# A change to a kernel

A Trainium2 kernel in raw Bass. Each change is traced through the code before it is run; then its result is given, and at the end why.

## The inputs

From the reference program:

~~~python
D_MODEL = 1024
BATCH = 1
SEQ = 256
DEPTH = 2
MEM_LEN = 256
GROUP_WIDTH = D_MODEL // 2
D_MIX = 3 * GROUP_WIDTH
MOBA_HEAD_DIM = 64
MOBA_HEADS = GROUP_WIDTH // MOBA_HEAD_DIM
MOBA_BLOCK = 256
MOBA_TOPK = 3
MOBA_Q_CHUNK = 16
HGRN_HEAD_DIM = 128
HGRN_HEADS = GROUP_WIDTH // HGRN_HEAD_DIM
HGRN_CHUNK = 64
MEM_HEAD_DIM = 128
MEM_HEADS = GROUP_WIDTH // MEM_HEAD_DIM
ROPE_THETA = 500000.0
ROPE_DIM = MOBA_HEAD_DIM // 4
NORM_EPS = 1e-6
IN_COLS = 3 * GROUP_WIDTH + 3 * GROUP_WIDTH + GROUP_WIDTH + D_MIX
CHUNK = 64
RMS_EPS = 1e-6
DN_HEADS = 4
DN_DK = 128
DN_DV = 128
DN_CONV = 4
DN_QKV = 2 * DN_HEADS * DN_DK + DN_HEADS * DN_DV
DN_VAL = DN_HEADS * DN_DV
RET_HEADS = 4
RET_DK = 128
RET_DV = 128
RET_QK = RET_HEADS * RET_DK
RET_VAL = RET_HEADS * RET_DV
ROPE_BASE = 10000.0
GN_EPS = 1e-5
POOL_WINDOWS = (2, 4, 8, 16)
POOL_GROUPS = 4
POOL_GROUP = 128
POOL_WIDTH = POOL_GROUPS * POOL_GROUP
N_BRANCH = 3
D_FF = -(-8 * D_MODEL // (3 * 256)) * 256
def setup_inputs(seed=0):
    out = dict(first_inputs(seed))
    for name, value in second_inputs(seed + 1).items():
        if name != "x":
            out[name + "_2"] = value
    return out
def setup_inputs(seed=0):
    import zlib
    import numpy as np
    out = dict(_drawn_inputs(seed))
    spreads = {}
    factors = {'moba_q_norm': 8.0,
     'moba_k_norm': 8.0,
     'hgrn_o_norm': 3.495,
     'mem_norm_g': 8.0,
     'mem_q_norm': 8.0,
     'mem_k_norm': 8.0,
     'hgrn_lb_logits': 3.122,
     'dn_out_norm_2': 3.759,
     'ret_out_norm_2': 3.28}
    for name, (base, spread) in spreads.items():
        noise = np.random.default_rng([zlib.crc32(name.encode()), seed]).standard_normal(out[name].shape)
        drawn = base * np.exp(spread * noise) if base else spread * noise
        out[name] = __import__('jax').numpy.asarray(drawn.astype(out[name].dtype))
    for name, factor in factors.items():
        out[name] = (out[name] * factor).astype(out[name].dtype)
    return out
~~~

## The kernel

This version passes the check below. Parts that the changes do not touch are left out, as marked.

~~~python
import numpy as np
import concourse.bass as bass
from concourse import mybir
import collections
from contextlib import ExitStack
P = 128
S = 256
TT = S // P
D = 1024
KD = D // P
DEPTH = 2
G = D // 2
MEM = 256
F32_COLS = 512
NH_A, DH_A = 8, 64
NH = 4
# ... lines 17 to 30 left out
CONST_AT = {}
_at = 0
for _n, _w in CONST_WIDTHS:
    CONST_AT[_n] = (_at, _w)
    _at += _w
CONST_COLS = _at
# ... lines 37 to 44 left out
def shape_constants():
# ... lines 46 to 50 left out
    upper = (i[:, None] <= i[None, :])
# ... lines 52 to 141 left out
SPLIT = SPLIT_A | RING_MIX | {f"B{l}.{g}" for l in range(DEPTH) for g in ["M0", "M1"] + [f"F{j}" for j in range(FF_G)] + ["E0", "E1"]}
# ... lines 143 to 167 left out
def mixer_program(nc, w, out):
    F = mybir.dt.float32
    FR = mybir.dt.float32r
# ... lines 171 to 174 left out
    with ctx:
        def sb(name, shape, dt=F):
            return ctx.enter_context(nc.sbuf_tensor(name, shape, dt))
        def sem(name):
            return ctx.enter_context(nc.semaphore(name))
        wt = sb("wt", [P, SLOTS, UNIT_K, F32_COLS])
        wt_byte = nc.sbuf_base - 4 * SLOTS * UNIT_K * F32_COLS
        ARENA = 38400
        arena = sb("arena", [P, ARENA])
        arena_byte = nc.sbuf_base - 4 * ARENA
        x = sb("x", [P, TT, D])
        hT = sb("hT", [P, TT, KD, P])
        hT_byte = nc.sbuf_base - 4 * TT * KD * P
        const = sb("const", [P, CONST_COLS])
        const_byte = nc.sbuf_base - 4 * CONST_COLS
        assert (const_byte - arena_byte) % (4 * LINE) == 0
        cols = sb("cols", [P, COL_A_ROWS + COL_B_ROWS])
        rot = sb("rot", [P, 2, 4, ROT])
        pos = sb("pos", [P, TT], mybir.dt.int32)
        small = sb("small", [P, 512])
        rs_in = sb("rs_in", [P, 40])
        rs_out = sb("rs_out", [P, 40])
        minus_half = sb("minus_half", [P, 32])
        g_qk = sb("g_qk", [P, DEPTH, 2, DH_A])
        a_log = sb("a_log", [P, DEPTH, NH])
# ... lines 200 to 205 stand in the diff
        ident, upper, ones = C("ident"), C("upper"), C("ones")
        level = C("level").rearrange("p (n i) -> p n i", n=len(LEVELS))
        band = C("band").rearrange("p (g b t) -> p g b t", g=4, b=3)
        early_turns = C("causal")[:, P:3 * P]
        upper_lower = const[:, CONST_AT["upper"][0]:CONST_AT["upper"][0] + 4 * P].rearrange("p (t i) -> p t i", t=2)[:, :, 0:P]
        lower = upper_lower[:, 1]
        assert CONST_AT["causal"][0] == CONST_AT["upper"][0] + 2 * P
        decay_c = C("ret_decay").rearrange("p (b h t) -> p b h t", b=2, h=NH)
        def region(at, *shape):
            n = int(np.prod(shape))
            assert at + n <= ARENA
            v = arena[:, at:at + n]
            if len(shape) == 1:
                return v
            names = "abcd"[:len(shape)]
            return v.rearrange(f"p ({' '.join(names)}) -> p {' '.join(names)}",
                               **{c: s for c, s in zip(names[:-1], shape[:-1])})
# ... lines 223 to 256 left out
        b_ml, b_kb, b_kt, b_wt, b_ss, b_vn, b_qd, b_eg = (take(1024), take(1024), take(512), take(512), take(512),
                                                          take(1024), take(512), take(512))
        b_rst, b_gr, b_gm, b_mh = take(1536), take(512), take(1024), take(1024)
        b_tmp, b_mx, b_pw, b_gf = take(1024), take(1024), take(512), take(1024)
        b_turn = take(512)
        assert at <= ARENA, at
        xT3, cT3 = region(b_x, 12, S), region(b_c, 12, S)
        conv = region(b_x, 12, S)
        kT, decT, atT = region(b_x + 1024, TT, NH, P), region(b_x + 2048, TT, NH, P), region(b_c + 2048, TT, NH, P)
# ... lines 266 to 272 stand in the diff
        ktl, wT_, ss_ = region(b_kt, NH, P), region(b_wt, NH, P), region(b_ss, NH, P)
        vn, qd, eg = region(b_vn, TT, NH, P), region(b_qd, NH, P), region(b_eg, NH, P)
        rst, rst_late = region(R2["K"], 2, NH, P), region(R2["Q"], NH, P)
        mx, t8 = region(R2["Q"], 4, S), region(R2["RK"], 8, P)
        g_mp, g_fp = region(b_e + 2048, D), region(b_gf, D)
        pw = region(b_pw, 4, P)
        late_turns = region(b_turn, 4 * P)
        def turn(n):
            v = early_turns[:, (n - 1) * P:n * P] if n < 3 else late_turns[:, (n - 3) * P:(n - 2) * P]
            return v[:, None, :].to_broadcast([P, NH, P])
        xs2 = region(b_e, TT, D)
        sq2 = region(b_e, 2048)
        sg = region(b_tmp, 2, 2, S)
# ... lines 286 to 291 stand in the diff
        mix_hi = [part(f"mix_hi{i}", [b_rst, b_gm][i], UNIT_K, F32_COLS) for i in range(MIX_HI)]
        mix_hT_hi = part("mix_hT_hi", b_tmp, TT, KD, P)
        mix_hT_rest = nc.alloc_sbuf_tensor_at("mix_hT_rest", [P, TT, KD, P], FR, offset=hT_byte)
        first_hi = [part("first_hi0", a_hi, UNIT_K, F32_COLS),
                    nc.alloc_sbuf_tensor_at("first_hi1", [P, UNIT_K, F32_COLS], FR, offset=const_byte + 4 * CONST_AT["cos"][0])]
        assert CONST_AT["ret_decay"][0] - CONST_AT["cos"][0] == UNIT_K * F32_COLS
        out_hi = [part(f"out_hi{i}", at_, UNIT_K, F32_COLS) for i, at_ in enumerate((a_qs, a_km))]
        mem_hi, mem_rest = part("mem_hi", a_PT, TT, KD, P), part("mem_rest", a_memT, TT, KD, P)
        first_hT_hi = part("first_hT_hi", R1["QH"], TT, KD, P)
        final_hi = part("final_hi", R1["QH"], UNIT_K, F32_COLS)
# ... lines 302 to 307 stand in the diff
        mres = region(R2["Q"], TT, D)
        po_hi, po_rest = part("po_hi", R2["K"], 4, S), part("po_rest", R2["PU"], 4, S)
        ret_hi, ret_rest = part("ret_hi", R2["RV"], TT, 4, P), part("ret_rest", R2["RQ"], TT, 4, P)
        dn_hi, dn_rest = part("dn_hi", R2["RG"], TT, 4, P), part("dn_rest", R2["Q"], TT, 4, P)
        sum_hi = [part(f"sum_hi{j}", R2[f"G{4 + j}"], TT, 4, P) for j in range(2)]
        sum_rest = [part(f"sum_rest{j}", R2[f"G{2 + j}"], TT, 4, P) for j in range(2)]
        staged_at = {"B0.RQ": (a_memh, a_memT), "B1.RQ": (R2["V"], R2["RQ"]), "B0.F0": (R2["RV"], R2["PU"]), "B1.F0": (R2["RV"], R2["PU"])}
        staged_raw = {at_: region(at_, UNIT_K, F32_COLS) for ats in staged_at.values() for at_ in ats}
        staged_rest = {at_: part(f"staged_rest{at_}", at_, UNIT_K, F32_COLS) for at_ in staged_raw}
# ... lines 317 to 326 left out
        gp = ctx.enter_context(nc.psum_tensor("gp", [P, 4, F32_COLS], F))
        mp = ctx.enter_context(nc.psum_tensor("mp", [P, 4, F32_COLS], F))
        loaded = {n: sem("loaded_" + n) for n in ("ident", "const", "const2", "gain0", "rows", "rows_b", "x", "mem0", "mem1", "gain1", "early", "late", "ba", "flips", "lower", "masks")}
# ... lines 330 to 342 left out
        def sig(name):
            if name not in named:
                named[name] = sem(name)
            return named[name]
# ... lines 347 to 350 left out
        def bank(step, *dims):
            v = mp[:, STEP_NO[step] % 4]
            if len(dims) == 2:
                n = dims[0] * dims[1]
                return v[:, 0:n].rearrange("p (a b) -> p a b", a=dims[0])
            return v[:, 0:dims[0]] if dims else v
# ... lines 357 to 455 left out
        def _(sp):
            sp.dma_start(const[:, 0:P], w["shape_constants"][:, 0:P]).then_inc(loaded["ident"], 16)
            for t in range(TT):
                sp.dma_start(region(a_S, TT, D)[:, t], w["mem"][0, t * P:(t + 1) * P, :]).then_inc(loaded[f"mem{t}"], 16)
# ... lines 460 to 462 left out
            for u in range(1, len(UNITS)):
                if u == 2:
                    sp.dma_start(x[:, :, :], w["x"][0].rearrange("(t p) d -> p t d", p=P)).then_inc(loaded["x"], 16)
                    for name, src in (("norm_g", "norm_g"), ("mix_pre", "mix_pre_norm_2"), ("ffn_pre", "ffn_pre_norm_2"),
                                      ("lb", "hgrn_lb_logits"), ("pool_scale", "pool_scale_2")):
                        r0, k = COL_A[name]
                        sp.dma_start(small[r0:r0 + DEPTH * k, 0:P], w[src].rearrange("l (k p) -> (l k) p", p=P)).then_inc(loaded["rows"], 16)
                    sp.dma_start(small[0:TAP_ROWS, P:2 * P], w["dn_conv_2"].rearrange("l w (k p) -> (l w k) p", p=P)).then_inc(loaded["rows_b"], 16)
                    for name, src in (("ret_g", "ret_out_norm_2"), ("do_g", "dn_out_norm_2"), ("mq_g", "mem_q_norm"), ("mk_g", "mem_k_norm"),
                                      ("ho_g", "hgrn_o_norm")):
                        r0, k = COL_B[name]
                        sp.dma_start(small[r0:r0 + DEPTH * k, P:2 * P], w[src].rearrange("l (k p) -> (l k) p", p=P)).then_inc(loaded["rows_b"], 16)
                if u == SLOTS + 1:
                    for c0, c1 in ((P, CONST_AT["cos"][0]), (CONST_AT["ret_decay"][0], CONST_AT["inv_freq"][0])):
                        sp.dma_start(const[:, c0:c1], w["shape_constants"][:, c0:c1]).then_inc(loaded["const"], 16)
                    c0 = LATER_AT["lower"][0]
                    sp.dma_start(flips, w["shape_constants"][:, c0:c0 + 2 * P]).then_inc(loaded["flips"], 16)
                    sp.dma_start(pos[:, :], w["positions"][0].rearrange("(t p) -> p t", p=P), allow_slow_non_contiguous=True).then_inc(loaded["gain1"], 16)
                    sp.dma_start(C("inv_freq"), w["shape_constants"][:, CONST_AT["inv_freq"][0]:CONST_COLS]).then_inc(loaded["gain1"], 16)
                    for l in range(DEPTH):
                        for dst, src in ((g_qk[:, l, 0], "moba_q_norm"), (g_qk[:, l, 1], "moba_k_norm"), (a_log[:, l], "dn_A_log_2"),
                                         (dt_bias[:, l], "dn_dt_bias_2")):
                            sp.dma_start(dst, w[src][l:l + 1].to_broadcast([P, dst.shape[1]])).then_inc(loaded["gain1"], 16)
                        sp.dma_start(w_ba[:, l], w["w_in_2"][l, :, BA_COL:BA_COL + 8].rearrange("(k p) n -> p k n", p=P)).then_inc(loaded["ba"], 16)
                if u in STAGED_UNITS:
# ... lines 488 to 494 left out
                    else:
                        sp.wait_ge(w_used, halves_until(last_unit(f"B{l - 1}.F{FF_G - 1}")))
                elif RING_AT[u] >= SLOTS:
                    sp.wait_ge(w_used, halves_until(RING_UNITS[RING_AT[u] - SLOTS]))
                if u == last_unit(f"A{DEPTH - 1}.O1") + SLOTS + 2:
                    c0 = LATER_AT["lower"][0]
                    sp.dma_start(lower, w["shape_constants"][:, c0:c0 + P]).then_inc(loaded["lower"], 16)
                if u == last_unit(f"A{DEPTH - 1}.O1") + 2 * SLOTS + 3:
                    c0 = LATER_AT["turn"][0]
                    for dst, c1 in ((early_turns, c0), (late_turns, c0 + 2 * P)):
                        sp.dma_start(dst, w["shape_constants"][:, c1:c1 + dst.shape[1]]).then_inc(loaded["masks"], 16)
                if u == last_unit(f"A{DEPTH - 1}.O1") + 2 * SLOTS + 2:
                    c0, c1 = CONST_AT["cos"][0], CONST_AT["ret_decay"][0]
                    sp.dma_start(const[:, c0:c1], w["shape_constants"][:, c0:c1]).then_inc(loaded["const2"], 16)
# ... lines 509 to 515 left out
        def _(pe):
            state = {"unit": 0, "step": 0}
            def begin(step, *waits):
                n = STEP_NO[step]
                assert n == state["step"], (step, STEPS[state["step"]])
                state["step"] += 1
                if n >= 4:
                    pe.wait_ge(step_read[n % 4], n // 4)
                for wait in waits:
                    pe.wait_ge(*wait)
            def end(ins):
                ins.then_inc(step_done, 1)
            def transposes(step, tiles, *waits):
                begin(step, *waits)
                for j, tile in enumerate(tiles):
                    last = nc.tensor.transpose(bank(step)[:, P * j:P * j + P], tile, ident)
                end(last)
            def split_part(n, t_range, tile_ready=None, terms=(0, 1, 2)):
# ... lines 534 to 542 left out
                if group in BY_COLUMN:
                    h_hi, h_rest = columns_of(group)
                    for k in range(k1, k1 + nk):
                        for c in range(4):
                            o = group_bank(group, c // 2)[:, S * (c % 2):S * (c % 2) + S]
                            for i, (a, b) in enumerate(((hi, h_hi), (hi, h_rest), (rest, h_hi))):
                                last = nc.tensor.matmul(o, a[:, k, P * c:P * c + P], b[:, :, k0 + k, :],
                                                        start=(k0 + k == 0 and c % 2 == 0 and i == 0),
                                                        stop=(k0 + k == KD - 1 and i == 2), skip_group_check=True)
                else:
                    for t in t_range:
                        if tile_ready is not None:
                            pe.wait_ge(*tile_ready(t))
                        for k in range(k1, k1 + nk):
                            kk = k0 + k
                            s_hi, s_rest = rows_of(group, kk, t)
                            for i in terms:
                                a, b = ((s_hi, hi), (s_hi, rest), (s_rest, hi))[i]
                                last = nc.tensor.matmul(group_bank(group, t), a, b[:, k, :],
# ... lines 562 to 575 left out
            def split_tail(count, between={}, signal=True, banks_of=None, rows=None):
                first = state["unit"]
                state["unit"] += count
                for t in range(TT):
                    for u in range(first, first + count):
# ... lines 581 to 594 left out
                        for n in range(parts_until(u - 1), parts_until(u)):
                            if (t, u - first, "halfway") in between and n > parts_until(u - 1):
                                between[t, u - first, "halfway"]()
                            last = split_part(n, (t,), terms=(2,) if rounded_first else (0, 1, 2))
                            if t == TT - 1:
                                last.then_inc(w_used, 1)
                        if t == 0 and signal and GROUPS[g][0][3:] in ("M0", "O0") and u == last_unit(GROUPS[g][0]):
                            last.then_inc(sig("first_half"), 1)
                    if t == 0 and signal:
                        last.then_inc(sig("first_tile"), 1)
# ... lines 605 to 629 left out
            pe.wait_ge(loaded["ident"], 16)
# ... lines 631 to 652 left out
            for l in range(DEPTH):
# ... lines 654 to 669 left out
                def hg_quad(step, keys, queries):
                    for h in range(NH):
                        last = nc.tensor.matmul(bank(step)[:, P * h:P * h + P], keys(h), queries(h), start=True, stop=True)
# ... lines 673 to 691 left out
                def mem_scores():
                    for h in range(NH):
                        begin(s(f"ms{h}"), read_out(s("kmT0")), read_out(s("kmT1")), read_out(s("qmT0")), read_out(s("qmT1")))
                        for t in range(TT):
                            last = nc.tensor.matmul(bank(s(f"ms{h}"), TT, MEM)[:, t, :].rearrange("p (a b) -> p a b", a=TT),
# ... lines 697 to 701 left out
                def mem_values():
                    for t in range(TT):
                        begin(s(f"om{t}"), *[read_out(s(f"mpt{h}")) for h in range(4)])
                        pe.wait_ge(group_read[GROUP_NO[s("VM")] % 2], GROUP_NO[s("VM")] // 2 + 1)
                        for h in range(NH):
                            for st in range(TT):
                                last = nc.tensor.matmul(bank(s(f"om{t}"))[:, P * h:P * h + P], mprT[:, h, 2 * t + st, :],
                                                        reg("A", "VM")[:, st, P * h:P * h + P], start=(st == 0), stop=(st == 1))
                        end(last)
                def hg_values():
                    for t in range(TT):
                        begin(s(f"hgo{t}"), read_out(s("hg0_0")), read_out(s("hg0_1")), read_out(s("hg8")), read_out(s("ihr")))
                        for h in range(NH):
# ... lines 715 to 717 left out
                            last = nc.tensor.matmul(o, hst[:, t, h, :], reg("A", "IH")[:, t, P * h:P * h + P], start=(t == 0), stop=True)
# ... lines 719 to 723 left out
                def attn_values():
                    for t in range(TT):
                        begin(s(f"oa{t}"), *[read_out(s(f"pt{h}")) for h in range(4, 8)])
                        pe.wait_ge(group_read[GROUP_NO[s("VA")] % 2], GROUP_NO[s("VA")] // 2 + 1)
                        for h in range(8):
                            for st in range(t + 1):
                                last = nc.tensor.matmul(bank(s(f"oa{t}"))[:, DH_A * h:DH_A * (h + 1)],
# ... lines 731 to 785 left out
            for l in range(DEPTH):
# ... lines 787 to 791 left out
                begin(s("ba"), (sig("ba_split"), 1))
                for k in range(KD):
                    for i, h_part in enumerate((mix_hT_hi, mix_hT_rest)):
                        last = nc.tensor.matmul(bank(s("ba"), TT, P)[0:16], w_ba_parts[:, l, k, :], h_part[:, :, k, :],
                                                start=(k == 0 and i == 0), stop=(k == KD - 1 and i == 1))
                end(last)
                split_units(s("Q"), 1)
                begin(s("bat"), read_out(s("ba")))
                for t in range(TT):
                    last = nc.tensor.transpose(bank(s("bat"))[:, 16 * t:16 * t + 16], ba_rows[0:16, P * t:P * t + P], ident[0:16, 0:16])
                end(last)
                split_units(s("Q"), 1)
                split_units(s("K"), 1)
                begin(s("cg"), (sig("gates_ready"), l + 1), (loaded["lower"], 16))
                gcol = small[:, 0:8]
                nc.tensor.matmul(bank(s("cg"))[:, 0:4], upper, gcol[:, 0:4], start=True, stop=True)
# ... lines 808 to 816 stand in the diff
                split_units(s("RV"), 2)
                split_units(s("PU"), 1)
                for j in range(3):
                    for t in range(TT):
                        transposes(s(f"bT{j}{t}"), [conv[:, 4 * j + q, t * P:t * P + P] for q in range(4)],
                                   (sig("conv_done"), 3 * l + j + 1))
                split_units(s("PU"), 1)
                split_units(s("RG"), 1)
# ... lines 825 to 827 left out
                for n in ("mm", "at"):
                    for t in range(TT):
                        begin(s(f"{n}{t}"), read_out(s(f"kT{t}")))
                        for h in range(NH):
                            k_t = kT[:, t, h, :]
                            right = conv[:, h, t * P:t * P + P] if n == "at" else k_t[:, ::-1] if t == 1 else k_t
                            last = nc.tensor.matmul(bank(s(f"{n}{t}"))[:, P * h:P * h + P], k_t, right, start=True, stop=True)
                        end(last)
                split_units(s("DZ"), 1)
                def quad(step, lhs, rhs, *waits):
                    begin(step, *waits)
                    for h in range(NH):
                        last = nc.tensor.matmul(bank(step)[:, P * h:P * h + P], lhs(h), rhs(h), start=True, stop=True)
                    end(last)
# ... lines 842 to 854 left out
                def retention_values():
                    for t in range(TT):
                        begin(s(f"ro{t}"), *[read_out(s(f"rs{i}")) for i in range(3)])
                        for h in range(NH):
# ... lines 859 to 861 left out
                            last = nc.tensor.matmul(o, (rst[:, 0, h, :], rst_late[:, h, :])[t], reg("B", "RV")[:, t, P * h:P * h + P],
                                                    start=(t == 0), stop=True)
                        end(last)
                def pool_means():
                    pu = reg("B", "PU")
                    for i in range(2):
                        begin(s(f"pm{i}"), (loaded["const2"], 16))
                        for q in range(2):
# ... lines 870 to 873 left out
                            last = nc.tensor.matmul(o[:, P:S], pu[:, 1, P * g:P * g + P], band[:, g, 2, :], start=False, stop=True)
                        end(last)
                def pool_mix():
                    for i in range(2):
                        begin(s(f"py{i}"), read_out(s(f"pm{i}")), (loaded["early"], 16 * (l + 1)))
                        for q in range(2):
                            last = nc.tensor.matmul(bank(s(f"py{i}"), 2, S)[:, q, :], pw[:, 2 * i + q, :], mx[:, 2 * i + q, :], start=True, stop=True)
# ... lines 881 to 918 left out
                for h in range(NH):
                    last = nc.tensor.matmul(bank(s("vn1"))[:, P * h:P * h + P], wT_[:, h, :], ss_[:, h, :], start=False, stop=(h == NH - 1),
# ... lines 921 to 927 left out
                for h in range(NH):
                    nc.tensor.matmul(bank(s("do1"))[:, P * h:P * h + P], qd[:, h, :], ss_[:, h, :], start=True, stop=False)
                    last = nc.tensor.matmul(bank(s("do1"))[:, P * h:P * h + P], atT[:, 1, h, :], vn[:, 1, h, :], start=False, stop=True)
# ... lines 931 to 971 left out
        def _(act):
# ... lines 973 to 1023 left out
            act.dma_start(small[0:16, 0:P], w["mem_norm_g"].rearrange("l (k p) -> (l k) p", p=P)).then_inc(loaded["gain0"], 16)
# ... lines 1025 to 1027 left out
            def square_memory(t):
                act.wait_ge(loaded[f"mem{t}"], 16)
# ... lines 1030 to 1045 left out
            for l in range(DEPTH):
# ... lines 1047 to 1083 left out
                if l == 0:
                    act.wait_ge(loaded["x"], 16)
# ... lines 1086 to 1197 left out
            for l in range(DEPTH):
# ... lines 1199 to 1251 left out
                nc.scalar.activation(small[:, 40:48], small[:, 40:48], ACT.Ln, bias=1.0).then_inc(sig("gate_parts"), 1)
# ... lines 1253 to 1277 left out
                act.dma_start(pw, w["pool_w_2"][l].rearrange("g c d -> c g d")).then_inc(loaded["early"], 16)
                act.dma_start(g_fp, w["ffn_post_norm_2"][l:l + 1].to_broadcast([P, D])).then_inc(loaded["late"], 16)
# ... lines 1280 to 1329 left out
                act.dma_start(g_mp, w["mix_post_norm_2"][l:l + 1].to_broadcast([P, D])).then_inc(loaded["late"], 16)
# ... lines 1331 to 1355 left out
                for j in range(FF_G):
# ... lines 1357 to 1359 left out
                    act.wait_ge(*summed(s(f"F{j}")))
# ... lines 1361 to 1374 left out
        def _(dve):
            chain = [0]
            def v(ins):
                chain[0] += 1
                ins.then_inc(v_chain, 1)
                dve.wait_ge(v_chain, chain[0])
# ... lines 1381 to 1383 left out
            def mul(o, i0, i1):
                return nc.vector.tensor_tensor(o, i0, i1, ALU.mult)
            def add(o, i0, i1):
                return nc.vector.tensor_tensor(o, i0, i1, ALU.add)
            def sub(o, i0, i1):
                return nc.vector.tensor_tensor(o, i0, i1, ALU.subtract)
            def ask(src, n, scale, eps, at=0):
                pow_widths.append((at, n))
                nc.vector.tensor_scalar(rs_in[:, at:at + n], src, scale, eps, ALU.mult, ALU.add).then_inc(pow_asked, 1)
# ... lines 1393 to 1400 left out
            def weight_rests(count):
                while halved[0] < count:
                    u, k, nk = PARTS[halved[0]]
                    dve.wait_ge(w_rounded, halved[0] + 1)
                    sub(rest_of(u)[:, k:k + nk, :], raw_of(u)[:, k:k + nk, :], rounded_part(u)[:, k:k + nk, :].bitcast(F))\
                        .then_inc(w_split, 1)
                    halved[0] += 1
            def over(v2, n, d):
                return v2[:, :, None].to_broadcast([P, n, d])
            def head_norm(vw, n, d, gain, scale, eps, tmp2):
# ... lines 1411 to 1413 left out
                v(mul(vw, vw, over(r, n, d)))
                if gain is not None:
                    v(mul(vw, vw, gain))
            def absolute(o, i):
                return nc.vector.scalar_tensor_tensor(o, i, -1.0, i, ALU.mult, ALU.max)
            def copy(o, i):
                return nc.vector.tensor_copy(o, i)
            nc.vector.memset(idle_rows[:, :].bitcast(F), 0.0).then_inc(sig("idle_rows"), 1)
            v(nc.vector.memset(minus_half[:, :], -0.5))
            dve.wait_ge(*computed("colM"))
            evac(copy(cols[:, 0:16], bank("colM", 16)), "colM")
            def gain_memory(t, q):
                dve.wait_ge(*computed(f"memT{2 * t + q}"))
                mul(mem_s[:, t, 4 * q:4 * q + 4, :], bank(f"memT{2 * t + q}", 4, P),
                    col("mem_norm_g", 0)[:, 4 * q:4 * q + 4][:, :, None].to_broadcast([P, 4, P])).then_inc(sig("mem_gained"), 1)
            def rest_of_memory(t, q):
                dve.wait_ge(sig("mem_rounded"), 2 * q + t + 1)
                sub(mem_rest[:, t, 4 * q:4 * q + 4, :], mem_s[:, t, 4 * q:4 * q + 4, :], mem_hi[:, t, 4 * q:4 * q + 4, :].bitcast(F))\
# ... lines 1432 to 1445 left out
            def rotation_angles():
                dve.wait_ge(loaded["ident"], 16)
                dve.wait_ge(loaded["gain1"], 16 * (2 + 4 * DEPTH))
# ... lines 1449 to 1451 left out
                v(nc.vector.tensor_scalar(pf, pos[:, :], 1.0, None, ALU.mult))
                v(mul(ang, pf[:, :, None].to_broadcast([P, 2, ROT]), C("inv_freq")[:, None, :].to_broadcast([P, 2, ROT])))
                v(nc.vector.tensor_scalar(tr, an, float(1 / (2 * np.pi)), ROUND_MAGIC, ALU.mult, ALU.add))
                v(nc.vector.tensor_scalar(tr, tr, ROUND_MAGIC, None, ALU.subtract))
                v(nc.vector.scalar_tensor_tensor(red, tr, -TWO_PI_PARTS[0], an, ALU.mult, ALU.add))
                v(nc.vector.scalar_tensor_tensor(red, tr, -TWO_PI_PARTS[1], red, ALU.mult, ALU.add))
                v(nc.vector.scalar_tensor_tensor(red, tr, -TWO_PI_PARTS[2], red, ALU.mult, ALU.add))
                v(nc.vector.tensor_scalar(red, red, 3.1415925, -3.1415925, ALU.min, ALU.max))
                v(nc.vector.scalar_tensor_tensor(co, red, -1.0, red, ALU.mult, ALU.min))
                nc.vector.tensor_scalar(co, co, float(np.pi / 2), None, ALU.add).then_inc(sig("angles"), 1)
            def zeros():
                dve.wait_ge(sig("rot_ready"), 1)
                v(copy(rot[:, :, 2:4, :], rot[:, :, 0:2, :]))
# ... lines 1465 to 1470 stand in the diff
                evac(mul(dst, bank(step, 4, P), src_gain[:, :, None].to_broadcast([P, 4, P])), step)
            def norm_tile(n, t, dst, meanwhile=None):
                dve.wait_ge(sig("x_sq"), 2 * n + t + 1)
                asked = ask(small[:, 360 + t:361 + t], 1, 1.0 / D, 1e-6)
                if meanwhile is not None:
                    meanwhile()
                r = given(asked)
                nc.vector.tensor_scalar(dst[:, t], x[:, t], r[:, 0:1], None, ALU.mult).then_inc(sig("x_normed"), 1)
            rows_split = [0]
            def h_rest(prefix, gain, t, hi, rest):
                for i in (2 * t, 2 * t + 1):
# ... lines 1482 to 1484 left out
                    for k in range(4):
                        c = 4 * (i % 2) + k
                        ins = nc.vector.scalar_tensor_tensor(rest[:, t, c, :], bank(st, 4, P)[:, k, :], gain[:, c:c + 1],
                                                             hi[:, t, c, :].bitcast(F), ALU.mult, ALU.subtract)
                    evac(ins, st)
            def next_rows(t, n, upcoming, rows_out):
# ... lines 1491 to 1498 left out
                if late_scale and t == 1:
                    dve.wait_ge(sig("x_sq"), 2 * n + TT)
                    r = given(ask(small[:, 360:362], TT, 1.0 / D, 1e-6))
                    copy(row_scale, r).then_inc(sig("x_normed"), TT)
            def scale_memory(l):
                for t in range(TT):
                    mul(mem_s[:, t], mem_hat[:, t], col("mem_norm_g", l)[:, :, None].to_broadcast([P, KD, P])).then_inc(sig("mem_gained"), 1)
            def memory_rests():
                for t in range(TT):
                    dve.wait_ge(sig("mem_rounded"), 4 + t + 1)
                    sub(mem_rest[:, t], mem_s[:, t], mem_hi[:, t].bitcast(F)).then_inc(sig("mem_scaled"), TT)
            for l in range(DEPTH):
# ... lines 1511 to 1516 left out
                if l == 0:
# ... lines 1518 to 1521 left out
                    evac(copy(cols[:, 16:COL_A_ROWS], bank("colA", COL_A_ROWS)[:, 16:COL_A_ROWS]), "colA")
                    dve.wait_ge(*computed("colB"))
                    evac(copy(cols[:, COL_A_ROWS:], bank("colB", COL_B_ROWS)), "colB")
# ... lines 1525 to 1534 left out
                for t in range(TT):
                    dve.wait_ge(sig("first_rounded"), TT * l + t + 1)
                    sub(first_hT_rest[:, t], hT[:, t], first_hT_hi[:, t].bitcast(F)).then_inc(sig("first_split"), 1)
                if l == 0:
                    r = rstd(small[:, 364:366], 2, 1.0 / D, 1e-6)
                    copy(small[:, 504:506], r).then_inc(sig("mem_rstd"), 1)
# ... lines 1541 to 1546 left out
                mul(km, km, over(given(asked), 8, P)).then_inc(sig("km_normed"), 1)
# ... lines 1548 to 1582 left out
                nc.vector.tensor_tensor_scan(cum.rearrange("p h s -> p (h s)"), restart, etmp.rearrange("p h s -> p (h s)"),
                                             0.0, ALU.mult, ALU.add).then_inc(sig("hg_factors"), 1)
                dve.wait_ge(sig("hg_factors"), 9 * l + 1)
                def diff(n):
                    m = 2 ** (n - 1)
                    ends = cum.rearrange("p h (c i) -> p h c i", i=64)[:, :, :, 63:64].rearrange("p h c o -> p h (c o)")
                    if n <= 6:
                        b = cum.rearrange("p h (b m) -> p (h b) m", m=2 * m)
                        dv = dtmp.rearrange("p h (b m) -> p (h b) m", m=2 * m)
                        sub(dv, b, b[:, :, m - 1:m].to_broadcast([P, 1024 // (2 * m), 2 * m])).then_inc(sig("hg_diff"), 1)
                    else:
                        c4 = cum.rearrange("p h (c i) -> p (h c) i", i=64)
                        d4 = dtmp.rearrange("p h (c i) -> p (h c) i", i=64)
                        if n == 7:
                            v(copy(d4[:, 1::2, :], c4[:, 1::2, :]))
                            sub(d4[:, 0::2, :], c4[:, 0::2, :], c4[:, 0::2, 63:64].to_broadcast([P, 8, 64])).then_inc(sig("hg_diff"), 1)
                        else:
# ... lines 1600 to 1606 left out
                            sub(d5[:, :, 0, :], c5[:, :, 0, :], two.to_broadcast([P, NH, 64])).then_inc(sig("hg_diff"), 1)
# ... lines 1608 to 1675 left out
                if l == 0:
                    dve.wait_ge(loaded["flips"], 16)
# ... lines 1678 to 1694 left out
                mul(qm, qm, over(given(asked), 8, P)).then_inc(sig("qm_normed"), 1)
# ... lines 1696 to 1703 left out
                for h in range(NH):
# ... lines 1705 to 1707 left out
                    nc.vector.tensor_scalar(mxv, mxv, P ** -0.5, None, ALU.mult).then_inc(sig("mem_max"), 1)
# ... lines 1709 to 1793 left out
            for l in range(DEPTH):
# ... lines 1795 to 1798 left out
                def add_result(names, gain, n, upcoming=(), rows_out=None):
# ... lines 1800 to 1813 left out
                    for t in range(TT):
# ... lines 1815 to 1828 left out
                        nc.vector.scalar_tensor_tensor(x[:, t], mres[:, t], r[:, 0:1], x[:, t], ALU.mult, ALU.add).then_inc(sig("x_tile"), 1)
# ... lines 1830 to 1835 left out
                def convolve(j):
                    dve.wait_ge(*group_in("QKV"[j]))
                    for d in (1, 2, 3):
                        if d > 1:
                            v(ins)
                        for k in range(4 * j, 4 * j + 4):
                            ins = nc.vector.scalar_tensor_tensor(cT3[:, k, d:], xT3[:, k, 0:S - d], taps[:, 3 - d, k:k + 1], cT3[:, k, d:],
                                                                 ALU.mult, ALU.add)
# ... lines 1844 to 1846 left out
                copy(ba_rows[0:16, 0:P], bank(s("ba"), S)[0:16, 0:P])
                evac(copy(ba_rows[0:16, P:S], bank(s("ba"), S)[0:16, S - 1:P - 1:-1]), s("ba"))
# ... lines 1849 to 1851 left out
                ba_rest = small[:, 112:128].rearrange("p (t h) -> p t h", t=2)
                v(copy(ba_rest, ba[:, :, 8:16]))
                v(add(small[:, 24:32].rearrange("p (t h) -> p t h", t=2), ba[:, :, 0:4], ba_rest[:, :, 0:4]))
                v(add(ba_rest[:, :, 4:8], ba_rest[:, :, 4:8], dt_bias[:, l][:, None, :].to_broadcast([P, 2, 4])))
                evac(add(small[:, 104:112].rearrange("p (t h) -> p t h", t=2), ba[:, :, 4:8], ba_rest[:, :, 4:8]), s("bat"))
                absolute(small[:, 32:40], small[:, 104:112]).then_inc(sig("ba_in"), 1)
                dve.wait_ge(sig("gate_parts"), l + 1)
# ... lines 1859 to 1866 stand in the diff
                dve.wait_ge(*computed(s("cg")))
                v(copy(small[:, 56:64], bank(s("cg"))[:, 0:8]))
                evac(sub(small[:, 64:72], bank(s("cg"))[:, 8:16], small[:, 56:64]), s("cg"))
                dve.wait_ge(*computed(s("gb0")))
                evac(sub(decay[:, 0], bank(s("gb0"), NH, P), over(small[:, 56:60], NH, P)), s("gb0"))
                dve.wait_ge(*computed(s("gb1")))
                v(sub(decay[:, 1], bank(s("gb1"), NH, P), over(small[:, 60:64], NH, P)))
                nc.vector.scalar_tensor_tensor(decay, decay, -1.0, decay, ALU.mult, ALU.min).then_inc(sig("decay_in"), 1)
# ... lines 1875 to 1887 left out
                mul(kv, kv, over(r[:, 8:16], 8, P)).then_inc(sig("dn_normed"), 1)
                v(nc.vector.tensor_scalar(q_scale, r[:, 0:8], P ** -0.5, None, ALU.mult))
                v(nc.vector.scalar_tensor_tensor(q_square, q_scale, 1.0 / P, q_scale, ALU.mult, ALU.mult))
# ... lines 1891 to 1894 left out
                v(mul(vv, vv, over(small[:, 16:24], 8, P)))
                dve.wait_ge(sig("decay_exp"), l + 1)
                v(mul(decay_b.rearrange("p t h i -> p (t h) i"), decay.rearrange("p t h i -> p (t h) i"), over(small[:, 16:24], 8, P)))
                v(mul(decT[:, 0], decay[:, 0], upper[:, None, :].to_broadcast([P, NH, P])))
                v(mul(decT[:, 1], decay[:, 1], lower[:, ::-1][:, None, :].to_broadcast([P, NH, P])))
                dve.wait_ge(*read_out(s("gb1")))
                v(mul(ktl, kv[:, 0:4, :], over(small[:, 88:92], NH, P)))
                v(mul(small[:, 152:156], small[:, 20:24], small[:, 84:88]))
                v(mul(kb, kv[:, 4:8, :], over(small[:, 152:156], NH, P)))
# ... lines 1904 to 1906 left out
                ident4 = ident[:, None, :].to_broadcast([P, NH, P])
                dve.wait_ge(loaded["masks"], 16 * 2)
                def level_parts(n):
                    return mul(ml, both_m, level[:, n, :][:, None, :].to_broadcast([P, NH, P]))
# ... lines 1911 to 1915 left out
                v(nc.vector.copy_predicated(both_m, upper.bitcast(mybir.dt.uint32)[:, None, :].to_broadcast([P, NH, P]), late_m[:, :, ::-1]))
# ... lines 1917 to 1921 left out
                v(sub(left_inv, ident4, ml))
# ... lines 1923 to 1925 left out
                evac(sub(both_inv, ident4, bank(s("mi"), NH, P)), s("mi"))
# ... lines 1927 to 1929 left out
                for n in range(len(LEVELS)):
# ... lines 1931 to 1935 left out
                    if n > 0:
# ... lines 1937 to 1942 left out
                        else:
                            for t in range(TT):
                                mul(invT[:, t], both_inv, upper_lower[:, t][:, None, :].to_broadcast([P, NH, P])).then_inc(sig("inverse"), 1)
                    if n < 6:
                        rests_until(18 + 2 * n)
                    if n == 0:
                        dve.wait_ge(loaded["const2"], 16)
# ... lines 1950 to 1967 left out
                    if n == 4:
# ... lines 1969 to 1974 left out
                        for i in range(2):
                            dve.wait_ge(sig("po_rounded"), 2 * l + i + 1)
                            for q in range(2):
                                ins = nc.vector.scalar_tensor_tensor(po_rest[:, 2 * i + q, :], bank(s(f"py{i}"), 2, S)[:, q, :],
# ... lines 1979 to 2010 left out
                for t in range(TT):
                    st = s(f"oT_r{t}")
                    dve.wait_ge(sig("ret_rounded"), 2 * l + t + 1)
                    for q in range(4):
                        ins = nc.vector.scalar_tensor_tensor(ret_rest[:, t, q, :], bank(st, 4, P)[:, q, :], col_b("ret_g", l)[:, q:q + 1],
# ... lines 2016 to 2049 left out
                dve.wait_ge(loaded["late"], 16 * 2 * (l + 1))
# ... lines 2051 to 2055 left out
                for j in range(FF_G):
# ... lines 2057 to 2063 left out
                    for t in range(TT):
                        ins = nc.vector.scalar_tensor_tensor(sg[:, j % 2, t], group_bank(n, t)[:, S:2 * S], row_scale[:, t:t + 1],
# ... lines 2066 to 2103 left out
~~~

## The check

Each version is built for the chip and then run in the instruction-level simulator with its race detector on. The run must end, and the outputs must be finite and agree with the reference within bounds. A version can fail by a data race, a semaphore race, a deadlock, NaN or inf, wrong values, a read of memory that it has not written, or a refusal by the build. The simulator fills memory that was never written with NaN and refuses most reads of bytes that still belong to an earlier tile.

## Change 1, to the kernel above

~~~diff
--- before.py
+++ after.py
@@ -200,6 +200,7 @@
         dt_bias = sb("dt_bias", [P, DEPTH, NH])
         w_ba = sb("w_ba", [P, DEPTH, KD, 8])
         w_ba_parts = sb("w_ba_parts", [P, DEPTH, KD, 16], FR)
+        gate_parts = sb("gate_parts", [P, 16], FR)
         def C(name):
             at, width = CONST_AT[name]
             return const[:, at:at + width]
@@ -266,7 +267,6 @@
         both_m, late_m = region(b_c + 1024, NH, P), region(b_c + 1536, NH, P)
         invT = region(b_e, TT, NH, P)
         both_inv, turned_inv, left_inv, yl = (region(b_e + 1024 + 512 * i, NH, P) for i in range(4))
-        gbc = region(b_ml, 8, P)
         ba_rows = region(b_e + 2048, S)
         decay = region(R2["G3"], TT, NH, P)
         ml, decay_b, kb = region(b_ml, NH, P), region(b_ml + 512, TT, NH, P), region(b_kb + 512, NH, P)
@@ -286,6 +286,7 @@
         def part(name, at, *shape):
             assert at + int(np.prod(shape)) <= ARENA
             return nc.alloc_sbuf_tensor_at(name, [P, *shape], FR, offset=arena_byte + 4 * at)
+        ones_r = nc.alloc_sbuf_tensor_at("ones_r", [P, P], FR, offset=const_byte + 4 * CONST_AT["ones"][0])
         idle_rows = part("idle_rows", a_o, F32_COLS)
         wt_rest = nc.alloc_sbuf_tensor_at("wt_rest", [P, SLOTS, UNIT_K, F32_COLS], FR, offset=wt_byte)
         wt_hi = [part(f"wt_hi{i}", [b_x + 2048, b_c + 1024, b_ml, b_kt][i], UNIT_K, F32_COLS) for i in range(SLOTS)]
@@ -302,6 +303,7 @@
         first_hT_rest = nc.alloc_sbuf_tensor_at("first_hT_rest", [P, TT, KD, P], FR, offset=hT_byte)
         gated_hi = [part(f"gated_hi{j}", R1[g], TT, 4, P) for j, g in enumerate(("QA", "VM", "QM"))]
         gated_rest = [part(f"gated_rest{j}", R1[f"Z{j}"], TT, 4, P) for j in range(3)]
+        gate_steps = part("gate_steps", b_ml, 2, TT, NH, P)
         hT_hi, hT_rest = part("hT_hi", R2["V"], TT, KD, P), part("hT_rest", R2["RQ"], TT, KD, P)
         hid_hi, hid_rest = part("hid_hi", R2["RV"], FF_G, 2, S), part("hid_rest", R2["RV"] + FF_G * 2 * S, FF_G, 2, S)
         assert R2["RV"] + 2 * FF_G * 2 * S <= b_x + 2048 and b_kt + 2048 <= b_qd
@@ -808,9 +810,9 @@
                 nc.tensor.matmul(bank(s("cg"))[:, 4:8], lower, gcol[:, 4:8], start=True, stop=True)
                 end(nc.tensor.matmul(bank(s("cg"))[:, 8:16], ones, gcol, start=True, stop=True))
                 for t in range(TT):
-                    begin(s(f"gb{t}"), (sig("gates_ready"), l + 1))
-                    for h in range(NH):
-                        last = nc.tensor.matmul(bank(s(f"gb{t}"))[:, P * h:P * h + P], gbc[:, NH * t + h, :], upper if t == 0 else lower[:, ::-1], start=True, stop=True)
+                    begin(s(f"gb{t}"), (sig("gate_steps"), l + 1))
+                    for i in range(2):
+                        last = nc.tensor.matmul(bank(s(f"gb{t}"), NH, P), ones_r[:, :], gate_steps[:, i, t], start=(i == 0), stop=(i == 1))
                     end(last)
                 split_units(s("K"), 1)
                 split_units(s("V"), 2)
@@ -1465,6 +1467,7 @@
                 dve.wait_ge(loaded["const"], 16 * 2)
                 dve.wait_ge(loaded["ba"], 16 * DEPTH)
                 v(copy(w_ba_parts[:, :, :, 0:8], w_ba[:, :, :, :]))
+                v(nc.vector.memset(ones_r[:, :].bitcast(F), 1.0))
                 sub(w_ba_parts[:, :, :, 8:16], w_ba[:, :, :, :], w_ba_parts[:, :, :, 0:8].bitcast(F)).then_inc(sig("ba_split"), 1)
             def normed_T(step, src_gain, dst):
                 dve.wait_ge(*computed(step))
@@ -1859,8 +1862,19 @@
                 gates = small[:, 0:8]
                 gates2 = gates.rearrange("p (t h) -> p t h", t=2)
                 v(nc.vector.scalar_tensor_tensor(gates, small[:, 104:112], 0.0, small[:, 40:48], ALU.max, ALU.add))
-                v(nc.vector.scalar_tensor_tensor(gates2, gates2, -1.0, small[:, 48:52][:, None, :].to_broadcast([P, 2, 4]), ALU.mult, ALU.mult))
-                copy(gbc, gates[:, :, None].to_broadcast([P, 8, P])).then_inc(sig("gates_ready"), 1)
+                nc.vector.scalar_tensor_tensor(gates2, gates2, -1.0, small[:, 48:52][:, None, :].to_broadcast([P, 2, 4]), ALU.mult, ALU.mult)\
+                    .then_inc(sig("gates_ready"), 1)
+                dve.wait_ge(sig("gates_ready"), l + 1)
+                gate_hi = gate_parts[:, 0:8]
+                v(copy(gate_hi, gates))
+                v(sub(gate_parts[:, 8:16], gates, gate_hi.bitcast(F)))
+                dve.wait_ge(loaded["lower"], 16)
+                for i in range(2):
+                    values = gate_parts[:, 8 * i:8 * i + 8].bitcast(F).rearrange("p (t h) -> p t h", t=TT)
+                    for t in range(TT):
+                        steps = upper_lower[:, t] if t == 0 else upper_lower[:, t, ::-1]
+                        ins = mul(gate_steps[:, i, t], steps[:, None, :].to_broadcast([P, NH, P]), over(values[:, t], NH, P))
+                ins.then_inc(sig("gate_steps"), 1)
                 rests_until(7)
                 convolve(0)
                 rests_until(8)
~~~

### Trace

1. The hunks in order:
   - A new SBUF tensor `gate_parts` [P, 16] float32r, 64 bytes a partition.
   - `gbc` (b_ml, 8 by 128 words) goes.
   - `ones_r` is a float32r name over the bytes of the constant `ones`.
   - `gate_steps` is 2·2·4·128 = 2048 float32r words from b_ml.
   - PE steps `gb0` and `gb1` change from four fp32 matmuls to two float32r matmuls, and wait on a new semaphore `gate_steps`.
   - A DVE memset of `ones_r` enters the function before `ba_split`.
   - The DVE gate code moves `gates_ready` to the product, splits the gates, and writes `gate_steps`.

2. Sizes and addresses. `gate_parts` is allocated after `const`, so `arena_byte`, `hT_byte` and `const_byte`, each taken right after its own allocation, do not move. The assert on `const_byte - arena_byte` keeps its value. The growth is 64 bytes.

3. Does the memset of `ones_r` meet the DMA that fills `ones`? It follows `dve.wait_ge(loaded["const"], 16 * 2)`. That count covers both DMAs, P to cos and ret_decay to inv_freq. `upper_lower` steps by 2P from `upper`, with an assert that `causal` starts at upper + 2P, so one 128-column constant lies between them; the width table is left out. The later reloads printed are cos to ret_decay, `lower` and the turn masks, and none is addressed at `ones`. The memset stores 1.0 over 1.0.

4. Does PE read `ones` beside the memset? The printed reads are `cg` (fp32) and `gb0`/`gb1` (through `ones_r`). `cg` waits `gates_ready` and `gb` waits `gate_steps`, both incremented by DVE after the memset, itself followed by a chain wait through `v`. No reader in the A layers is printed. The first read under the new name comes after a write under that name, and 1.0 is exact in any rounded format. `idle_rows` is prepared with the same bitcast memset.

5. Gate split. Could a DVE read overtake a DVE write? The Trainium skill's VectorE page warns that the drain does not make a same-engine read after write safe. The product to `gates2` increments `gates_ready`, and the next line is `dve.wait_ge(sig("gates_ready"), l + 1)`: 1 in layer 0, 2 in layer 1. `v(copy(gate_hi, gates))` waits, then `v(sub(...))` waits, and only then do the four products read `gate_parts`. Each hand-over has its own wait.

6. Operand shapes, run by hand. i=0, t=0: `values` is columns 0:8 as [P, 2, 4], `values[:, 0]` is [P, 4], and `over` makes [P, 4, 128]. `steps` is `upper`, broadcast to [P, 4, 128]. The output `gate_steps[:, 0, 0]` is [P, 4, 128]. i=0, t=1: `upper_lower[:, 1, ::-1]` is `lower` reversed, as in the `decT[:, 1]` product. i=1, t=1 uses columns 12:16. All inputs are SBUF and start at partition 0, so no two inputs start in different quadrants.

7. Is one increment enough for four products? Only the last `ins` signals. The skill's PSUM page gives the VectorE queue as strict FIFO, and the four products share that engine, so the last one's completion stands for the others. They write disjoint 512-word blocks.

8. Who else owns b_ml to b_ml + 2048? `wt_hi[2]` is UNIT_K·512 words there. UNIT_K is 4 if the pairs b_rst + b_gr and b_gm + b_mh, 2048 words each, just hold a `mix_hi` unit. So the new second half lies in the same buffer as the old first half. Are earlier PE reads of `wt_hi` finished? DVE has already read `bank(s("ba"))` and the `bat` bank. Those PE steps come after all the previous layer's matmuls, and the skill's TensorE page says matmuls complete in program order. Rounding writes to that slot precede the matmuls that consume them. Which buffer the early B units round into is in left-out lines; a `wt_hi[2]` use there would already have overlaid `gbc`.

9. Later owners inside B: `ml` is words 0:512, `decay_b` 512:1536, `kb` 1536:2048. The first printed write is to `decay_b`, after DVE waited `computed(s("gb0"))` and `computed(s("gb1"))`; `kb` and `ml` come after it. PE has then read all of `gate_steps`. In layer 1 the rewrite follows the same DVE program.

10. The new `dve.wait_ge(loaded["lower"], 16)`: can it close a cycle? SP issues that DMA at u = last A unit + SLOTS + 2. With SLOTS = 4 (four `wt_hi` entries) that is the sixth B unit, after waiting for the unit four earlier on the ring, the last A unit. PE runs that unit before `bat` and `cg`, without needing `gates_ready`. It does need that unit's rest from DVE. The `rests_until` lines before the gates are left out, and the next printed one is 7.

11. Continuing step 10: the later printed counts, 18 + 2n at the levels after `DZ`, fit a count in units. A first printed call of 7 fits six units already handled, and a rest of the sixth unit requires its load, which SP issues after `lower`. On that count `lower` is already under way when DVE reaches the wait. `lower` is loaded once, so in layer 1 the wait passes at once.

12. PE side. The wait on `lower` stays before `cg`, and `gb` follows it. `bank(step, NH, P)` is 512 fp32, one 2 KiB bank. i=0 has start, clearing the bank's written bits; i=1 adds to the same 512 columns. No other group opens in that bank, since `begin` waits `step_read`. Both operands are float32r in SBUF, with K = M = 128 and N = 512.

13. Values. Before: out[m, n] = Σ_k g[k]·upper[k, n], since `gbc` was constant over m. Now: Σ_k 1·(hi[k] + rest[k])·upper[k, n], the same sum, and for t=1 with the reversed `lower`. Mask entries are 0 and 1, so the products stay at their rounded values. The rest carries the bits that hi dropped, so the loss is that of a second rounding. `decay` subtracts the fp32 `cg` column from this and takes `min(-d, d)`; a tiny difference is harmless.

14. Weighing. No certain fault appears. The riskiest access is the write of `gate_steps` over `wt_hi[2]` and the later `decay_b`/`kb` bytes; the `ba`/`bat` waits close it before and `computed(s("gb1"))` after. The remaining doubts are the unprinted `rests_until` calls ahead of the `lower` wait and an unprinted early reader of `ones`. The forecast is that it passes.

Verdict before the run: it passes the check (chance of passing: 80 in 100).

### Result

The version read memory that it had not written, or went out of bounds.

~~~text
RuntimeError: Attempt to read data for sbuf tensor const (id: 10) accessed memory that's potentially conflicting with
  - ones_r_49 (line 289, 
~~~

## Trying a fix

The message, cut after "line 289, ", refuses a read of `const` because its bytes conflict with `ones_r_49`; line 289 is the `ones_r` allocation the change added over `ones`. The memset before `ba_split` stores through that name, so the bytes then belong to `ones_r`. Later `cg` still reads `ones`, a slice of `const`, and `gates_ready` puts it after the memset. Equal values do not help. The stopping instruction is not shown; `cg` is the likely one.

A repair must give the rounded ones separate bytes. The 128 words from `b_kt` serve: `ktl` is first written there after `computed(s("gb1"))`. The memset must then run per layer. Reading `cg` through `ones_r` would leave unprinted readers exposed; no other printed constant is overlaid this way by the change.

~~~diff
--- before.py
+++ after.py
@@ -287,5 +287,5 @@
             assert at + int(np.prod(shape)) <= ARENA
             return nc.alloc_sbuf_tensor_at(name, [P, *shape], FR, offset=arena_byte + 4 * at)
-        ones_r = nc.alloc_sbuf_tensor_at("ones_r", [P, P], FR, offset=const_byte + 4 * CONST_AT["ones"][0])
+        ones_r = part("ones_r", b_kt, P)
         idle_rows = part("idle_rows", a_o, F32_COLS)
         wt_rest = nc.alloc_sbuf_tensor_at("wt_rest", [P, SLOTS, UNIT_K, F32_COLS], FR, offset=wt_byte)
@@ -1468,5 +1468,4 @@
                 dve.wait_ge(loaded["ba"], 16 * DEPTH)
                 v(copy(w_ba_parts[:, :, :, 0:8], w_ba[:, :, :, :]))
-                v(nc.vector.memset(ones_r[:, :].bitcast(F), 1.0))
                 sub(w_ba_parts[:, :, :, 8:16], w_ba[:, :, :, :], w_ba_parts[:, :, :, 0:8].bitcast(F)).then_inc(sig("ba_split"), 1)
             def normed_T(step, src_gain, dst):
@@ -1866,4 +1865,5 @@
                     .then_inc(sig("gates_ready"), 1)
                 dve.wait_ge(sig("gates_ready"), l + 1)
+                v(nc.vector.memset(ones_r[:, :].bitcast(F), 1.0))
                 gate_hi = gate_parts[:, 0:8]
                 v(copy(gate_hi, gates))
~~~

`ones` stays under `const`, so `cg` meets no foreign bytes. Each layer's memset completes before `gate_steps` rises, and DVE rewrites `b_kt` as `ktl` only after `gb1`. Earlier `wt_hi[3]` reads on PE end before `ba`, which DVE has awaited. No SBUF is added. The new risk is an unprinted tenant of `b_kt` between the gates and `ktl`; the second half of `gate_steps` and the `lower` wait are also still unproved. Passing is likelier than not. Chance of passing: 80 in 100.

The patched version passed the check.

The run, which was not on a chip, confirms that ending the overlay of `ones` ends the refusal. The patched program computes the same sums from the same ones at another address, so the patch only quiets the check. What is given up is a name needing no arena space, and each layer repeats the memset. That `b_kt` is free from the memset until `ktl`, with no `wt_hi[3]` read by the B units in between, was a guess at left-out lines. "A repair must give the rounded ones separate bytes" is too strong: reads under the owning name also satisfy the rule, and no "unprinted readers" are shown.

## Why change 1 failed

The deciding rule comes from the check and the message: most reads under one name of bytes last written under another name are refused. Before the change the printed code had a single name for the bytes of `ones`, `const`, so the DMA that filled them and `cg` agreed on the owner.

A chip has no tensor names: the memset puts 1.0 over the 1.0 that the all-ones matmul needs, in sound order, so only the checker objects.

The trace in hindsight. Step 4 went wrong. It listed the very pair, "`cg` (fp32) and `gb0`/`gb1` (through `ones_r`)", and closed it with the order of increments and with "The first read under the new name comes after a write under that name". It tested the new name only, and assumed that equal bytes, correctly ordered, may be read under either name.

Step 3 treated the memset as harmless because it stores "1.0 over 1.0"; that settles the value, not the ownership. Step 14 ranked `gate_steps` over `wt_hi[2]` as the riskiest access and left an "unprinted early reader of `ones`" among its doubts, when a printed later reader was exposed; its "No certain fault appears" is false. The patched version passed with `gate_steps` and the wait on `lower` unchanged, so neither of those doubts hid a second fault.

To carry over. When a change lays a second tensor name over part of an existing buffer and writes through it, list every later read of those bytes under the old name as well as the new one. In this simulator most reads under one name are refused while the bytes were last written under the other, even if the values are equal and the order is sound; a new write under the reading name makes them legal again.
